# A change to a kernel

A Trainium2 kernel in Tile. Each change is traced through the code before it is run; then its result is given, and at the end why.

## The inputs

From the reference program:

~~~python
D_MODEL = 1024
BATCH = 1
SEQ = 512
DEPTH = 2
MIX_HALF = D_MODEL // 2
GMLP_GROUPS = 4
GMLP_DIM = MIX_HALF // GMLP_GROUPS
GMLP_CHUNK = 128
HGRN_HEADS = 4
HGRN_DK = 128
HGRN_DV = MIX_HALF // HGRN_HEADS
HGRN_CHUNK = 32
A_WIDTH = GMLP_GROUPS * GMLP_DIM
B_KWIDTH = HGRN_HEADS * HGRN_DK
B_VWIDTH = HGRN_HEADS * HGRN_DV
MIX_SPLITS = (A_WIDTH, A_WIDTH, B_KWIDTH, B_KWIDTH, B_VWIDTH, B_VWIDTH)
MIX_IN = 2 * A_WIDTH + 2 * B_KWIDTH + 2 * B_VWIDTH
MIX_OUT = A_WIDTH + B_VWIDTH
RWKV_HEAD = 64
RWKV_HEADS = D_MODEL // RWKV_HEAD
RWKV_DECAY_LORA = 64
RWKV_AAA_LORA = 64
RWKV_GATE_LORA = 128
D_FF = ((8 * D_MODEL // 3 + 127) // 128) * 128
N_EXPERTS = 8
TOP_K = 2
D_FF_EXPERT = D_FF // 2
N_EVEN = (DEPTH + 1) // 2
N_ODD = DEPTH // 2
RMS_EPS = 1e-6
LN_EPS = 1e-5
GN_EPS = 64e-5
F32 = jnp.float32
kernel_name = 'hybrid_gmlp_hgrn2_rwkv7_moe'
_first_inputs = setup_inputs
_narrow_inputs = setup_inputs
~~~

The reference program's inputs, by name, type and shape:

~~~text
x: float32 [1, 512, 1024]
norm_mix_g: float32 [2, 1024]
norm_ffn_g: float32 [2, 1024]
norm_out_g: float32 [1024]
mix_w_in: float32 [1, 1024, 3072]
mix_w_out: float32 [1, 1024, 1024]
gmlp_norm_g: float32 [1, 4, 128]
gmlp_w_s: float32 [1, 4, 128, 128]
gmlp_b_s: float32 [1, 4, 128]
hgrn_lb_logits: float32 [2, 512]
hgrn_onorm_g: float32 [1, 128]
ffn_w_gate: float32 [1, 1024, 2816]
ffn_w_up: float32 [1, 1024, 2816]
ffn_w_down: float32 [1, 2816, 1024]
rwkv_mix: float32 [1, 6, 1024]
rwkv_w_r: float32 [1, 1024, 1024]
rwkv_w_k: float32 [1, 1024, 1024]
rwkv_w_v: float32 [1, 1024, 1024]
rwkv_w_o: float32 [1, 1024, 1024]
rwkv_w0: float32 [1, 1024]
rwkv_w1: float32 [1, 1024, 64]
rwkv_w2: float32 [1, 64, 1024]
rwkv_a0: float32 [1, 1024]
rwkv_a1: float32 [1, 1024, 64]
rwkv_a2: float32 [1, 64, 1024]
rwkv_g1: float32 [1, 1024, 128]
rwkv_g2: float32 [1, 128, 1024]
rwkv_k_k: float32 [1, 1024]
rwkv_k_a: float32 [1, 1024]
rwkv_r_k: float32 [1, 16, 64]
rwkv_ln_g: float32 [1, 1024]
rwkv_ln_b: float32 [1, 1024]
moe_router: float32 [1, 1024, 8]
moe_router_b: float32 [1, 8]
moe_w_gate: float32 [1, 8, 1024, 1408]
moe_w_up: float32 [1, 8, 1024, 1408]
moe_w_down: float32 [1, 8, 1408, 1024]
~~~

## The kernel

This version passes the check below. Parts that the changes do not touch are left out, as marked.

~~~python
from contextlib import ExitStack
import numpy as np
import concourse.bass as bass
import concourse.tile as tile
from concourse import mybir
F32 = mybir.dt.float32
F32R = mybir.dt.float32r
F16 = mybir.dt.float16
BF16 = mybir.dt.bfloat16
U32 = mybir.dt.uint32
I32 = mybir.dt.int32
AF = mybir.ActivationFunctionType
OP = mybir.AluOpType
PS = bass.MemoryType.PSUM
T = 512
D = 1024
KD = D // 128
NTT = T // 128
C = 64
NCH = T // C
# ... lines 21 to 34 left out
def lay_out(i):
# ... lines 36 to 55 left out
    o["w_k"] = _ws(i["rwkv_w_k"][0])
    o["w_rk"] = i["rwkv_w_r"][0].reshape(KD, 128, D)
    o["w_vk"] = i["rwkv_w_v"][0].reshape(KD // 2, 2, 128, 2, 512).transpose(3, 0, 2, 1, 4)
# ... lines 59 to 82 left out
class Trunk:
    def __init__(self, ctx, tc, I):
        self.ctx, self.tc, self.nc, self.I = ctx, tc, tc.nc, I
        nc = self.nc
        self.consts = ctx.enter_context(tc.tile_pool(name="consts", bufs=1))
        self.wp = ctx.enter_context(tc.tile_pool(name="weights", bufs=3))
# ... lines 89 to 122 left out
        self.indr = c.tile([128, KD, 2], F32, name="indr")
        nc.vector.tensor_mul(self.indr, self.ind2[:, None, :].to_broadcast([128, KD, 2]),
                             self.vec[:, VEC["r_k"], None].to_broadcast([128, KD, 2]))
        self.bon = c.tile([128, NTT, 16], F32, name="bon")
        self.eps_gn = c.tile([128, 1], F32, name="eps_gn")
        nc.gpsimd.memset(self.eps_gn, 64e-5)
        nc.scalar.activation(self.bon[:, 0, 0:1], self.eps6, AF.Copy)
    def load_h(self, pool, src):
        self.hp = pool
        self.h = [pool.tile([128, T], F32, name=f"h{k}", bufs=1) for k in range(KD)]
        for k in range(KD):
            (self.nc.sync if k % 2 else self.nc.scalar).dma_start(self.h[k], src[k])
    def v(self, name, j=0):
        s = VEC[name]
        return self.vec[:, s.start + j:s.start + j + 1]
    def ps(self):
        return self.psp.tile([128, 512], F32, name="ps")
    def t(self):
        return self.tmp.tile([128, T], F32, name="tmp", bufs=5)
    def raw_w(self, src):
        kt, m = src.shape[1], src.shape[2]
        raw = self.wp.tile([128, 1024], F32, name="wraw", bufs=3)[:, :kt * m]
        self.nc.sync.dma_start(raw, src.rearrange("p k c -> p (k c)"))
        return raw
    def weight(self, src):
        return self.split_w(self.raw_w(src), src.shape[1])
    def split_w(self, raw, kt):
        nc = self.nc
        n = raw.shape[1]
        hi = self.wp.tile([128, 1024], F32R, name="whi", bufs=2)[:, :n]
        lo = self.wp.tile([128, 1024], F32R, name="wlo", bufs=2)[:, :n]
        nc.scalar.activation(hi, raw, AF.Copy)
        nc.vector.tensor_sub(lo, raw, hi.bitcast(F32))
        return hi.rearrange("p (k c) -> p k c", k=kt), lo.rearrange("p (k c) -> p k c", k=kt)
    def split(self, pool, src, name, bufs):
        nc = self.nc
        hi, lo = (pool.tile([128, T], F32R, name=name, bufs=2 * bufs) for _ in range(2))
        nc.scalar.activation(hi, src, AF.Copy)
        nc.vector.tensor_sub(lo, src, hi.bitcast(F32))
        return hi, lo
    def mm_w(self, ps, w, x, k0, ktot, order=None):
        nc = self.nc
        hi, lo = w
        for m, j in enumerate(order or range(hi.shape[1])):
            k = k0 + m
# ... lines 168 to 174 stand in the diff
        for b in range(nb):
            hi, lo = self.weight(src[b])
            for j in range(nk):
                k = b * nk + j
                xh, xl = x[k]
                for i, ps in enumerate(pss):
                    s = slice(i * 128, (i + 1) * 128)
                    nc.tensor.matmul(ps, xh[:, s], hi[:, j], start=(k == 0), stop=False)
                    nc.tensor.matmul(ps, xh[:, s], lo[:, j], start=False, stop=False)
                    nc.tensor.matmul(ps, xl[:, s], hi[:, j], start=False, stop=(k == nb * nk - 1))
    def square(self, parts, k):
        sq = self.t()
        self.nc.scalar.activation(sq, self.h[k], AF.Square)
        if k:
            self.nc.gpsimd.tensor_add(sq, sq, parts.pop())
        parts.append(sq)
    def rms_stats(self, parts):
        nc = self.nc
        ps = self.ps()
        for i in range(NTT):
            nc.tensor.matmul(ps[:, i:i + 1], parts[0][:, i * 128:(i + 1) * 128], self.mean_col, start=True, stop=True)
        return self.rsqrt(ps[:, :NTT], self.eps6, "rms")
    def rsqrt(self, ms, eps, name):
        nc = self.nc
        n = ms.shape[1]
        s = self.small.tile([128, n], F32, name=name + "s")
        nc.scalar.activation(s, ms, AF.Sqrt, bias=eps[:, 0:1])
        r = self.small.tile([128, n], F32, name=name + "r")
        nc.vector.reciprocal(r, s)
        return r
    def bcast_rows(self, r, out=None):
        nc = self.nc
        rh = self.small.tile([128, NTT], F32R, name="rh")
        nc.vector.tensor_copy(rh, r)
        rl = self.small.tile([128, NTT], F32, name="rl")
        nc.vector.tensor_sub(rl, r, rh.bitcast(F32))
        ps = self.ps()
        for m, z in enumerate((rh.bitcast(F32), rl)):
            d = self.tmp.tile([128, T], F32R, name="tmp", bufs=5)
            for i in range(NTT):
                nc.vector.tensor_scalar(d[:, i * 128:(i + 1) * 128], self.ident, z[:, i:i + 1], None, op0=OP.mult)
            nc.tensor.matmul(ps, self.ones_r, d, start=(m == 0), stop=(m == 1))
        if out is None:
            out = self.hp.tile([128, T + 1], F32, name="rB", bufs=1)[:, 1:]
        nc.scalar.activation(out, ps, AF.Copy)
        return out
    def scaled(self, gname, k, pair):
        hi, lo = pair
        g = self.v(gname, k)
        self.nc.scalar.activation(hi, self.h[k], AF.Copy, scale=g)
        self.nc.vector.scalar_tensor_tensor(lo, self.h[k], g, hi.bitcast(F32), op0=OP.mult, op1=OP.subtract)
        return hi, lo
    def next_pair(self):
        return [self.xgp.tile([128, T + 1], F32R, name="xg", bufs=2 * KD) for _ in range(2)]
    def even_mixer(self):
        nc, tc, I = self.nc, self.tc, self.I
        with ExitStack() as ctx:
# ... lines 232 to 234 left out
            for k in range(KD):
                xg.append(self.scaled("g_mix0", k, [p.tile([128, T], F32R, name="xg", bufs=2 * KD) for _ in range(2)]))
# ... lines 237 to 239 left out
            for hh in range(4):
                pfs.append(self.ps())
                self.mm_w(pfs[hh], self.weight(I["w_f"][hh]) if hh else first, xg, 0, KD)
# ... lines 243 to 268 left out
            scanm = p.tile([128, NCH, C], F32, name="scanm")
# ... lines 270 to 277 left out
            for hh in range(4):
# ... lines 279 to 282 left out
                kk = p.tile([128, NCH, C], F32, name="kk", bufs=4)
                nc.vector.tensor_scalar(kk, f.rearrange("p (c s) -> p c s", c=NCH), -1.0, 1.0, op0=OP.mult, op1=OP.add)
# ... lines 285 to 287 left out
                b3 = b.rearrange("p (c s) -> p c s", c=NCH)
                bc = self.t()
                bc3 = bc.rearrange("p (c s) -> p c s", c=NCH)
                nc.vector.tensor_sub(bc3, b3, b3[:, :, C // 2 - 1:C // 2].to_broadcast([128, NCH, C]))
                ro = p.tile([128, NCH], F32, name="rho", bufs=4)
                nc.vector.tensor_add(ro[:, :NCH - 1], bc3[:, :NCH - 1, C - 1], b3[:, 1:, C // 2 - 1])
                nc.scalar.activation(ro[:, :NCH - 1], ro[:, :NCH - 1], AF.Exp)
                en = self.t()
                nc.scalar.activation(en, bc, AF.Exp, scale=-1.0)
                ep = p.tile([128, NCH, C], F32, name="ep", bufs=4)
                nc.scalar.activation(ep, bc3, AF.Exp)
                nc.vector.tensor_mul(kk, kk, en.rearrange("p (c s) -> p c s", c=NCH))
                k2 = p.tile([128, NCH - 1, C], F32, name="ks", bufs=4)
                nc.vector.tensor_mul(k2, kk[:, :NCH - 1], ro[:, :NCH - 1, None].to_broadcast([128, NCH - 1, C]))
                qd.append(ep)
                kd.append(kk)
                ks.append(k2)
                rho.append(ro)
            for hh in range(4):
                pq = self.ps()
                self.mm_w(pq, self.weight(I["w_q"][hh]), xg, 0, KD)
                q = self.t()
                nc.vector.tensor_mul(q, pq, rB)
                nc.scalar.activation(q, q, AF.Silu)
                nc.vector.tensor_mul(qd[hh], qd[hh], q.rearrange("p (c s) -> p c s", c=NCH))
            pi = [self.ps() for _ in range(NTT)]
            self.mm_x(pi, I["w_i"], xg)
            vi = []
            for i in range(NTT):
                t = p.tile([128, 512], F32, name="tm", bufs=9)
                nc.scalar.activation(t, pi[i], AF.Copy, scale=r[:, i:i + 1])
                vi.append(t)
            sm = []
            for hp in range(2):
# ... lines 322 to 324 left out
                for a in range(2):
                    for c in range(NCH):
# ... lines 327 to 332 left out
            for hh in range(4):
# ... lines 334 to 340 left out
                kst.append(kt)
            po = [self.ps() for _ in range(NTT)]
            R = [None] * 4
            us = []
            def unit_u(g):
                pu = self.ps()
                self.mm_w(pu, self.weight(I["w_u"][g]), xg, 0, KD)
# ... lines 348 to 350 left out
                us.append(u)
            for c in range(NCH):
# ... lines 353 to 355 left out
                if c < NCH - 1:
                    pinc = self.ps()
                for hh in range(4):
# ... lines 359 to 364 left out
                    if c < NCH - 1:
# ... lines 366 to 376 left out
            for i in range(NTT):
# ... lines 378 to 382 left out
                oz.append(o)
# ... lines 384 to 390 left out
            pv = [self.ps() for _ in range(NTT)]
            self.mm_x(pv, I["w_v"], xg)
            vn = []
            mv = p.tile([128, NTT * 4, 2], F32, name="mv", bufs=1)
            for i in range(NTT):
                t = p.tile([128, 512], F32, name="tm", bufs=9)
                nc.scalar.activation(t, pv[i], AF.Gelu_apprx_tanh, scale=r[:, i:i + 1])
                for g in range(4):
                    st = p.tile([128, 6], F32, name="bn", bufs=4)
                    nc.vector.bn_stats(st, t[:, g * 128:(g + 1) * 128])
                    nc.vector.bn_aggr(mv[:, i * 4 + g], st)
                vn.append(t)
# ... lines 403 to 409 left out
            for hh in range(4):
                pz = self.ps()
                self.mm_w(pz, self.weight(I["w_z"][hh]), xg, 0, KD)
# ... lines 413 to 432 left out
            for n in range(KD):
                ps = self.ps()
                self.mm_w(ps, self.weight(I["w_mo"][n]), y, 0, KD, (4, 5, 6, 7, 0, 1, 2, 3))
                nc.vector.tensor_add(self.h[n], self.h[n], ps)
                self.ahead("g_ffn0", n, 0)
    def ahead(self, gname, n, o):
# ... lines 439 to 441 left out
        self.xw.append(self.next_pair())
# ... lines 443 to 445 left out
        self.xg.append([z[:, o:o + T] for z in self.xw[n]])
        self.scaled(gname, n, self.xg[n])
        self.square(self.parts, n)
    def dense_ffn(self):
        nc, tc, I = self.nc, self.tc, self.I
        with ExitStack() as ctx:
# ... lines 452 to 454 left out
            def gate_up(n):
                pg, pu = self.ps(), self.ps()
                self.mm_w(pg, self.weight(I["ffn_g"][n]), xg, 0, KD)
                if n == 0:
                    self.r = self.rms_stats(self.parts)
                self.mm_w(pu, self.weight(I["ffn_u"][n]), xg, 0, KD)
# ... lines 461 to 463 left out
            first.append(gate_up(1))
            for n in range(22):
# ... lines 466 to 472 left out
                y.append(self.split(p, u, "y", 22))
            for n in range(KD):
                ps = self.ps()
                for k0, k1 in ((0, 8), (8, 16), (16, 22)):
                    self.mm_w(ps, self.weight(I["ffn_d"][n, :, k0:k1]), y, k0, 22)
                nc.vector.tensor_add(self.h[n], self.h[n], ps)
                self.ahead("g_mix1", n, 1)
    def rwkv(self, hpool):
        nc, tc, I = self.nc, self.tc, self.I
        NH = 2
        self.ht_d = tc.dram_tile([NTT, 128, D], F32, name="ht_d")
        v_d = tc.dram_tile([T, D], F32, name="v_d")
        kbt_d = tc.dram_tile([NCH, NH, 128, 512], F32, name="kbt_d")
        L, Rt = "left", "right"
        pool = lambda st, name, side: st.enter_context(tc.tile_pool(name=name, bufs=1, side=side, reuse_waits="tile"))
        DEC = float(np.exp(-0.5))
        omm, omka, msk, eps_gn = self.omm, self.omka, self.msk, self.eps_gn
        s_xs, s_xn, s_kb, s_ca, s_xk = (ExitStack() for _ in range(5))
# ... lines 491 to 507 left out
        def keep_rows(i):
            for b in range(2):
# ... lines 510 to 512 left out
                t = xkp.tile([128, T + 1], F32R, name="xk", bufs=16).bitcast(F32)[:, :T]
# ... lines 514 to 518 left out
        def hidden_mm(ws, prev):
            ps = []
            for prev in (prev,):
                hi, lo = ws[prev]
                p_ = self.ps()
                o = 1 - prev
                for k in range(KD):
                    xh, xl = hg[k]
                    nc.tensor.matmul(p_, hi[:, k], xh[:, o:o + T], start=(k == 0), stop=False)
                    nc.tensor.matmul(p_, hi[:, k], xl[:, o:o + T], start=False, stop=False)
                    nc.tensor.matmul(p_, lo[:, k], xh[:, o:o + T], start=False, stop=(k == KD - 1))
                ps.append(p_)
            return ps
        def hidden(ps):
            ts = []
            for prev in (0, 1):
                t = self.t()
                nc.vector.tensor_mul(t, ps[prev], rB[:, 1 - prev:1 - prev + T])
                ts.append(t)
# ... lines 538 to 554 left out
        scanm = cap.tile([128, NCH, C], F32, name="scanm")
        nc.gpsimd.memset(scanm, 1.0)
        nc.gpsimd.memset(scanm[:, :, 0:1], 0.0)
        xkp = pool(s_xk, "xk", Rt)
        xn = []
        for k in range(KD):
# ... lines 561 to 563 left out
            xn.append(t)
# ... lines 565 to 575 left out
        def mixed(i, k, pair):
            t = self.t()
            if i == 3:
                nc.scalar.activation(t, xn[k][:, :T], AF.Copy, scale=self.v("mix", i * 8 + k))
            else:
                nc.vector.tensor_scalar(t, xn[k][:, :T], self.v("mix", i * 8 + k), None, op0=OP.mult)
            x = self.t()
            nc.vector.scalar_tensor_tensor(x, xn[k][:, 1:], omm[:, i * 8 + k:i * 8 + k + 1], t,
                                           op0=OP.mult, op1=OP.add)
            hi, lo = pair
            nc.scalar.activation(hi, x, AF.Copy)
            nc.gpsimd.tensor_sub(lo, x, hi.bitcast(F32))
            return hi, lo
        def stream(i, k):
            return mixed(i, k, xs())
        cum = [cap.tile([128, T], F32, name="cum", bufs=KD) for _ in range(KD)]
        al = {n: cap.tile([128, T], F32, name="al", bufs=KD) for n in range(KD)}
        ahead = stream(0, 0)
        hi2, lo2 = self.weight(I["wa2"])
        for n in range(KD):
            for q, dst, b in ((0, cum, "w0"), (1, al, "a0")):
                s = slice(64 * q, 64 * q + 64)
                p_ = self.ps()
                nc.tensor.matmul(p_, hi2[s, n], wa[0][s], start=True, stop=False)
                nc.tensor.matmul(p_, hi2[s, n], wa[1][s], start=False, stop=False)
                nc.tensor.matmul(p_, lo2[s, n], wa[0][s], start=False, stop=True)
                last = nc.scalar.activation(dst[n], p_, AF.Sigmoid, bias=self.v(b, n))
            nc.vector.tensor_tensor_scan(cum[n], scanm.rearrange("p c s -> p (c s)"), cum[n], 0.0, OP.mult, OP.add)
        t = hidden(h2)
        nc.scalar.activation(t, t, AF.Sigmoid)
        dual = self.consts.tile([128, 2 * T], F32R, name="dual")
        gh = [dual[:, :T], dual[:, T:]]
        nc.scalar.activation(gh[0], t, AF.Copy)
        nc.vector.tensor_sub(gh[1], t, gh[0].bitcast(F32))
        for i in range(NTT):
            keep_rows(i)
        hpool.close()
        s_r = ExitStack()
        rp = pool(s_r, "rwkv", L)
        def after(ins, pre):
            tc.add_manual_dep(ins.ins, pre.ins.name, mybir.DependencyInfo(mybir.DependencyClass.NoSync,
                              mybir.DependencyReason.DATA), reason="one table set at a time")
            return ins
        PE = rp.tile([128, KD, NCH], F32, name="pe")
        KBt = kbp.tile([128, KD, NTT, 4, C], F32, name="KB")
        KB = [KBt[:, n] for n in range(KD)]
        xk = []
        P = [z.rearrange("p (i e s) -> p i e s", i=NTT, e=2) for z in cum]
        RK = [rp.tile([128, NTT, 4, C], F32, name="RK", bufs=KD) for _ in range(KD)]
        pr = [self.ps() for _ in range(KD)]
        for k in range(KD):
            xh, xl = stream(0, k) if k else ahead
            hi, lo = (z[:, 0] for z in self.weight(I["w_rk"][k:k + 1].rearrange("k p c -> p k c")))
            for n in range(KD):
                s = slice(n * 128, (n + 1) * 128)
                nc.tensor.matmul(pr[n], hi[:, s], xh, start=(k == 0), stop=False)
                nc.tensor.matmul(pr[n], hi[:, s], xl, start=False, stop=False)
                nc.tensor.matmul(pr[n], lo[:, s], xh, start=False, stop=(k == KD - 1))
            xk.append(mixed(2, k, [xkp.tile([128, T + 1], F32R, name="xk", bufs=16)[:, :T] for _ in range(2)]))
        for n in range(KD):
            ip = KB[n][:, :, 1:3].rearrange("p i e s -> p i (e s)")
            ex = after(nc.scalar.activation(ip, cum[n].rearrange("p (i s) -> p i s", i=NTT), AF.Exp, scale=DEC), last)
            ex = after(nc.scalar.activation(cum[n], cum[n], AF.Exp, scale=-DEC), last)
            nc.gpsimd.tensor_copy(PE[:, n], cum[n].rearrange("p (c s) -> p c s", c=NCH)[:, :, C - 1])
        for n in range(KD):
            nc.vector.tensor_mul(RK[n][:, :, 0:4:3], pr[n].rearrange("p (i e s) -> p i e s", i=NTT, e=2), P[n])
        bon = self.bon
        prods, rns = {}, {}
        def key1(n):
# ... lines 645 to 651 stand in the diff
            hi, lo = xs()
            nc.scalar.activation(hi, sq, AF.Copy)
            nc.gpsimd.tensor_sub(lo, sq, hi.bitcast(F32))
            nc.scalar.activation(t, al[n], AF.Identity, scale=self.v("k_a", n), bias=omka[:, n:n + 1])
            nc.vector.tensor_mul(t, t, pk)
            nc.vector.tensor_mul(kb[:, :, 0:4:3], t.rearrange("p (i e s) -> p i e s", i=NTT, e=2), kb[:, :, 1:3])
            prods[n] = hi, lo
        def key2(n):
            pq = self.ps()[:8, :128]
            for m, z in enumerate(prods.pop(n)):
                for i in range(NTT):
                    nc.tensor.matmul(pq, ind8[:, i], z[:, i * 128:(i + 1) * 128], start=(m + i == 0),
                                     stop=(m == 1 and i == NTT - 1))
            rn = cap.tile([8, 128], F32, name="rn", bufs=2)
            nc.vector.tensor_scalar(rn, pq, 1e-24, None, op0=OP.max)
            after(nc.scalar.activation(rn, rn, AF.Sqrt), ex)
            nc.vector.reciprocal(rn, rn)
            rh, rl = (cap.tile([8, 128], F32R, name="rr", bufs=4) for _ in range(2))
# ... lines 670 to 683 stand in the diff
            kk = RK[n][:, :, 1:3].rearrange("p i e s -> p i (e s)")
            pb = self.ps()
            for i in range(NTT):
                for m in range(2):
                    nc.tensor.matmul(pb[:, i * 128:(i + 1) * 128], sel8[:, i], rn[m], start=(m == 0), stop=(m == 1))
            nc.vector.tensor_mul(kk, kk, pb.rearrange("p (i s) -> p i s", i=NTT))
            (nc.gpsimd if n < KD - 2 else nc.vector).tensor_mul(a, a, kk)
            nc.vector.tensor_mul(kb[:, :, 1:3], kb[:, :, 1:3], al[n].rearrange("p (i e s) -> p i e s", i=NTT, e=2))
            nc.vector.tensor_mul(RK[n][:, :, 1:3, 1:], RK[n][:, :, 1:3, 1:], P[n][:, :, :, :C - 1])
        def flip(c, hf):
# ... lines 694 to 700 stand in the diff
                nc.gpsimd.tensor_mul(s_, blk, PE[:, n4, c:c + 1].to_broadcast([128, 4, 128]))
            return s_
        def flop(c, hf, s_):
            pt = self.ps()
            for j in range(4):
                nc.tensor.transpose(pt[:, j * 128:(j + 1) * 128], s_[:, j], self.ident)
            kt = self.t()
            nc.scalar.activation(kt, pt, AF.Copy)
            nc.sync.dma_start(kbt_d[c, hf], kt)
        def v_mm(b, kp, pv, w, xs_):
            hi, lo = w
            for j in range(2):
                k = 2 * kp + j
                xh, xl = xs_[j]
# ... lines 715 to 721 stand in the diff
                if i % 2 and not b:
                    nc.vector.tensor_copy(t, pv[i])
                else:
                    nc.scalar.activation(t, pv[i], AF.Copy)
                nc.sync.dma_start(v_d[i * 128:(i + 1) * 128, b * 512:(b + 1) * 512], t)
        xv = []
        def v_prep(k):
            if k < 2:
                pair = [cap.tile([128, T], F32R, name="al", bufs=KD) for _ in range(2)]
            elif k < 4:
                pair = [cap.tile([128, T], F32R, name="cum", bufs=KD) for _ in range(2)]
            else:
                pair = [xkp.tile([128, T + 1], F32R, name="xk", bufs=16)[:, :T] for _ in range(2)]
            xv.append(mixed(3, k, pair))
        for n in range(KD):
# ... lines 737 to 764 stand in the diff
        s_sc, s_inv = ExitStack(), ExitStack()
        scp = pool(s_sc, "scores", L)
        xvp = pool(s_inv, "xv", Rt)
        BS = [[None] * NCH for _ in range(NH)]
        AK = [[None] * NTT for _ in range(NH)]
        NT, XA = [None] * 2, [None] * 2
        flat = "p i e s -> p (i e s)"
        AKt = {}
        for th in range(2):
            for hf in range(NH):
                for i in (2 * th, 2 * th + 1):
                    AKt[hf, i] = scp.tile([128, 4, 2, C], F32, name="ak", bufs=8)
        for th in range(2):
            XA[th] = [scp.tile([128, 2, 16, 32], F32, name="X", bufs=2), None]
        for th in range(2):
            XA[th][1] = scp.tile([128, 2, 16, 32], F32, name="A21", bufs=2)
        def scores(th):
            X, A21 = XA[th]
            for hf in range(NH):
                for c in range(4 * th, 4 * th + 4):
                    e, i = c % 2, c // 2
                    bs = scp.tile([128, 4, 2, C], F32, name="bs", bufs=16)
                    if e == 0:
                        AK[hf][i] = AKt[hf, i]
                    ak = AK[hf][i]
                    nat = slice(64 * e, 64 * e + 64)
                    q0 = 64 * (1 - e)
                    lo, hi = slice(q0, q0 + 32), slice(q0 + 32, q0 + 64)
                    ps = [self.ps().rearrange("p (h t) -> p h t", h=4) for _ in range(2)]
                    for j in range(4):
                        for b in range(2):
                            q = slice(64 * b, 64 * b + 64)
                            blk = lambda z: z[hf * 4 + j].rearrange(flat)[q, c * 128:(c + 1) * 128]
                            nc.tensor.matmul(ps[b][:, j], blk(KB), blk(RK), start=True, stop=True)
                    hs = slice(hf * 8, hf * 8 + 8)
                    for b in range(2):
                        h_ = slice(hf * 8 + b, hf * 8 + 8, 2)
                        mb = msk[:, 0:1, :].to_broadcast([128, 4, C])
                        ma = msk[nat, 1:2, :].to_broadcast([64, 4, C])
                        nc.scalar.activation(X[lo, i % 2, h_], ps[b][lo, :, lo], AF.Copy)
                        nc.scalar.activation(X[hi, i % 2, h_], ps[b][hi, :, hi], AF.Copy)
                        nc.scalar.activation(A21[lo, i % 2, h_], ps[b][lo, :, hi], AF.Copy)
                        if th:
                            nc.scalar.activation(bs[:, :, b], ps[b][:, :, 64 * e:64 * e + 64], AF.Copy)
                            nc.scalar.activation(ak[nat, :, b], ps[b][nat, :, q0:q0 + 64], AF.Copy)
                        else:
                            nc.vector.tensor_mul(bs[:, :, b], ps[b][:, :, 64 * e:64 * e + 64], mb)
                            nc.vector.tensor_mul(ak[nat, :, b], ps[b][nat, :, q0:q0 + 64], ma)
                    BS[hf][c] = bs.rearrange("p a b t -> p (a b) t")
                    if th:
                        for z, j, qs in ((BS[hf][c], 0, (0, 1)), (ak.rearrange("p a b t -> p (a b) t"), 1, (e,))):
                            for q in qs:
                                z_ = z[64 * q:64 * q + 64]
                                nc.gpsimd.affine_select(z_, z_, pattern=[[0, 8], [1, C]], base=-j, channel_multiplier=-1,
                                                        compare_op=OP.is_ge, fill=0.0)
                    if e:
                        AK[hf][i] = AK[hf][i].rearrange("p a b t -> p (a b) t")
                    yield
        NN = [None] * 2
        def invert(th):
            X = XA[th][0].rearrange("p i h t -> p (i h) t")
            sq = lambda: xsp.tile([128, 32, 32], F32, name="xs", bufs=2)
            A = sq()
            nc.vector.transpose(A, X.rearrange("p n t -> p t n"))
            N = sq()
            nc.vector.memset(N, 0.0)
            nc.vector.memset(N.rearrange("p a b -> p (a b)")[:, 0:1024:33], -1.0)
            for j in range(31):
                m, w = 31 - j, j + 1
                t = A[:, :w, :m].rearrange("p b a -> p a b")
                nc.vector.tensor_mul(t, A[:, j + 1:, j:j + 1].to_broadcast([128, m, w]),
                                     N[:, j:j + 1, :w].to_broadcast([128, m, w]))
                nc.vector.tensor_sub(N[:, j + 1:, :w], N[:, j + 1:, :w], t)
                yield
            NTc = sq()
            nc.vector.transpose(NTc.rearrange("p n t -> p t n"), N)
            NNc = scp.tile([128, 32, 32], F32, name="X", bufs=2)
            nc.vector.transpose(NNc.rearrange("p n s -> p s n"), N.rearrange("p t s -> p s t"))
            NN[th] = NTc, NNc
            yield
        def run(g, n=99):
            for _ in range(n):
                if next(g, "end") == "end":
                    return
        def merge(th):
            NTc, NNc = NN[th]
            nt = ntp.tile([128, 32, 64], F32, name="nt", bufs=2)
            for q in range(2):
                a, b = slice(64 * q, 64 * q + 32), slice(64 * q + 32, 64 * q + 64)
                nc.gpsimd.memset(nt[b, :, :32], 0.0)
                nc.scalar.activation(nt[b, :, 32:], NTc[b], AF.Copy)
                nc.vector.tensor_copy(nt[a, :, :32], NTc[a])
            NT[th] = nt
            A21 = XA[th][1].rearrange("p i h t -> p (i h) t")
            G = [self.t().rearrange("p (n s) -> p n s", n=16) for _ in range(2)]
            S_ = [(b, e) for b in range(2) for e in range(2)]
            part = {e: (slice(64 - 64 * e, 96 - 64 * e), slice(96 - 64 * e, 128 - 64 * e)) for e in range(2)}
            pg = {k: self.ps().rearrange("p (n s) -> p n s", n=16) for k in S_}
            for b, e in S_:
                lo, hi = part[e]
                for n in range(16):
                    nc.tensor.matmul(pg[b, e][hi, n], A21[lo, 16 * b + n], NNc[lo, 16 * b + n], start=True, stop=True)
                nc.scalar.activation(G[b][hi], pg[b, e][hi], AF.Copy)
            pm = {k: self.ps().rearrange("p (n s) -> p n s", n=16) for k in S_}
            for b, e in S_:
                lo, hi = part[e]
# ... lines 871 to 908 stand in the diff
        Sb = [sp.tile([128, KD, 128], F32, name="S", bufs=2) for _ in range(2)]
        for j in range(2):
            for q in range(2):
                nc.gpsimd.memset(Sb[j][64 * q:64 * q + 64, :, 64 - 64 * q:128 - 64 * q], 0.0)
        SP = [[None] * NCH for _ in range(NH)]
        st = {}
        def step1(hf, c):
            e, i = c % 2, c // 2
            nat, opp = slice(64 * e, 64 * e + 64), slice(64 * (1 - e), 64 * (1 - e) + 64)
            vu = sp.tile([128, 512], F32, name="vu", bufs=3)
            nc.sync.dma_start(vu[nat], v_d[c * 64:(c + 1) * 64, hf * 512:(hf + 1) * 512])
            kt = None
            if c < NCH - 1:
                kt = sp.tile([128, 512], F32, name="kt", bufs=3)
                nc.sync.dma_start(kt, kbt_d[c, hf])
            pyz = self.ps()
            if c:
                for j in range(4):
                    n = hf * 4 + j
                    nc.tensor.matmul(pyz[:, j * 128:(j + 1) * 128], RK[n].rearrange(flat)[:, c * 128:(c + 1) * 128],
                                     Sb[(c - 1) % 2][:, n], start=(j == 0), stop=False, skip_group_check=True)
            for hd in range(8):
                hs = slice(hd * 64, hd * 64 + 64)
                nc.tensor.matmul(pyz[opp, hs], AK[hf][i][nat, hd], vu[nat, hs], start=(c == 0 and hd == 0), stop=False,
                                 skip_group_check=True)
            z = self.t()
            nc.scalar.activation(z[opp], pyz[opp], AF.Copy)
            st[hf] = e, i, nat, opp, vu, kt, pyz, z
        def step2(hf, c):
            e, i, nat, opp, vu, kt, pyz, z = st[hf]
            pu = self.ps()
            for hd in range(8):
                hs = slice(hd * 64, hd * 64 + 64)
                nc.tensor.matmul(pu[opp, hs], NT[i // 2][opp, (i % 2) * 16 + hf * 8 + hd], z[opp, hs], start=True, stop=True)
            nc.vector.tensor_copy(vu[opp], pu[opp])
        def step3(hf, c):
            e, i, nat, opp, vu, kt, pyz, z = st[hf]
            if c == NCH - 1:
                return
            n4 = slice(hf * 4, hf * 4 + 4)
            pst = self.ps()[:, :256].rearrange("p (n v) -> p n v", n=4)
            for hd in range(8):
                j, q = divmod(hd, 2)
                nc.tensor.matmul(pst[64 * q:64 * q + 64, j], kt[:, hd * 64:hd * 64 + 64], vu[:, hd * 64:hd * 64 + 64],
                                 start=True, stop=True)
# ... lines 954 to 961 left out
            if c < NCH - 2:
                s_ = SP[hf][c + 1] = sp.tile([128, 4, 64], F32, name="SP", bufs=2)
                for q in range(2):
                    d = slice(64 * q, 64 * q + 64)
                    nc.gpsimd.tensor_mul(s_[d], S[d, n4, d], PE[d, n4, c + 1:c + 2].to_broadcast([64, 4, 64]))
        def step4(hf, c):
            e, i, nat, opp, vu, kt, pyz, z = st[hf]
# ... lines 969 to 972 left out
            if e == 0:
                if i < 2:
                    Y[i, hf] = sp.tile([128, 512], F32, name="Y", bufs=4)
# ... lines 976 to 1008 left out
        def steps(c):
            for f in (step1, step2, step3, step4):
                for hf in range(NH):
                    f(hf, c)
        def steps(c, g=None):
            for f in (step1, step2, step3, step4):
                for hf in range(NH):
                    f(hf, c)
                    if g:
                        run(g, 1)
        for c in range(4):
            steps(c, inv)
        run(inv)
        merge(1)
        lng, lnb = (scp.tile([128, D], F32, name="X", bufs=2) for _ in range(2))
        for j, z in enumerate((lng, lnb)):
            src = I["ln_gb"]
            nc.sync.dma_start(z, bass.AP(tensor=src.tensor, offset=src.offset + j * D, ap=[[0, 128], [1, D]]))
        g2 = [scp.tile([128, D], F32R, name="A21", bufs=2) for _ in range(2)]
# ... lines 1028 to 1030 left out
        def half(a):
            out = []
            for m in range(KD // 2):
# ... lines 1034 to 1039 left out
                for n in (2 * m, 2 * m + 1):
# ... lines 1041 to 1044 left out
                    out.append((z[:, 0], z[:, 1]))
            return out
        held, raws, yy = {}, {}, {}
        order = [(b, kp) for b in range(2) for kp in range(KD // 2)]
        def out_mm(hf, pss, done):
            for m, (b, kp) in enumerate(order[::-1] if hf else order):
                if not (hf and m < 2):
                    if not (hf and m < 3):
                        raws[b, kp] = self.raw_w(I["w_oo"][b, kp])
                    held[b, kp] = self.split_w(raws[b, kp], 2)
                hi, lo = held[b, kp]
                for j in range(2):
                    yh, yl = yy[hf][2 * kp + j]
                    first, last = m % 4 == 0 and j == 0, m % 4 == 3 and j == 1
                    for a in range(2):
                        s = slice(a * 128, a * 128 + 128)
                        for z, w, f, l in ((yh, hi, first, False), (yh, lo, False, False), (yl, hi, False, last)):
# ... lines 1062 to 1075 left out
        for c in range(4, NCH):
# ... lines 1077 to 1096 left out
    def open_mw(self):
        st = ExitStack()
        self.mw = st.enter_context(self.tc.tile_pool(name="moew", bufs=1, side="left", reuse_waits="tile"))
        self.eraw = []
        self.mw_close = st.close
# ... lines 1102 to 1105 left out
    def moe(self, out, rw, stop=False):
        nc, tc, I = self.nc, self.tc, self.I
# ... lines 1108 to 1110 left out
        st = ExitStack()
        def pool(name, side, **kw):
            return st.enter_context(tc.tile_pool(name=name, bufs=1, side=side, reuse_waits="tile", **kw))
        def w_load(j):
            raw = self.mw.tile([128, 1024], F32, name="eraw", bufs=MW)
            nc.sync.dma_start(raw, I["e_w"][j // NP, j % NP])
            self.eraw.append(raw)
        banks = lambda n: [self.ps() for _ in range(n)]
# ... lines 1119 to 1121 left out
        kp = pool("keep", Rt)
        p = pool("moe", Rt)
        ht = [kp.tile([128, D], F32, name="ht", bufs=NTT) for _ in range(NTT)]
# ... lines 1125 to 1132 left out
        oB = self.bcast_load(kp, I["rows"], D, D, "oB")
# ... lines 1134 to 1165 left out
        small = lambda name, *s, dt=F32: kp.tile([128, *s], dt, name=name)
# ... lines 1167 to 1174 left out
        def route(hf, X0, X1, Z, pss):
            h2 = slice(2 * hf, 2 * hf + 2)
            for a in range(2):
# ... lines 1178 to 1185 left out
                for b, Xb in enumerate((X0, X1)):
# ... lines 1187 to 1233 left out
            for a in range(2):
# ... lines 1235 to 1240 left out
                x16.append(x)
# ... lines 1242 to 1256 left out
        if stop:
# ... lines 1258 to 1260 left out
            st.close()
# ... lines 1262 to 1300 left out
        for c0, c1_ in zip(cuts, cuts[1:]):
            while c0 < c1_:
                n = min(128, c1_ - c0)
                tiles.append((c0, n))
                c0 += n
        def pieces(e):
            o = []
            for j, (s, n) in enumerate(tiles):
                a, b = max(s, e * CAP), min(s + n, (e + 1) * CAP)
                if a < b:
                    o.append((j, a - s, a - e * CAP, b - a))
            return o
        xes = {}
        def gather(e):
# ... lines 1315 to 1333 left out
            if e == NE - 1:
                for j, (c, n) in enumerate(LAST_ROWS):
# ... lines 1336 to 1353 left out
        def take(j):
            prepare(j + AHEAD)
            return conv.pop(j)
# ... lines 1357 to 1361 left out
        fss = kp.tile([128, NTT, 2], F32, name="fss")
        zo = {}
        def emit_rows(e, b):
            done = []
            for j, (s, n) in enumerate(tiles):
                if e * CAP < s + n <= (e + 1) * CAP:
# ... lines 1368 to 1370 left out
                    if e == NE - 1 and b:
                        yh, yl = (spare(F32R) for _ in range(2))
# ... lines 1373 to 1381 left out
            elif e == NE - 1:
                for i in range(NTT):
                    last(i, 0, came[i])
                for i in range(NTT):
                    t = self.ps()
                    for m, (j, n, y) in enumerate(done):
                        nc.tensor.matmul(t, back[:n, j, i * 128:(i + 1) * 128], y[:n], start=(m == 0),
                                         stop=(m == len(done) - 1))
                    last(i, b, t)
        def spare(dt=F32):
            return self.mw.tile([128, 1024], dt, name="eraw", bufs=MW)[:, :512]
        def last(i, b, t):
# ... lines 1394 to 1406 left out
        def combine(t, i, b, w, pre=None):
            hs = ht[i][:, b * 512:(b + 1) * 512]
            op = nc.vector.scalar_tensor_tensor(hs, t, w, hs, op0=OP.mult, op1=OP.add)
            if pre is not None:
                tc.add_manual_dep(op.ins, pre.ins.name, mybir.DependencyInfo(mybir.DependencyClass.NoSync,
# ... lines 1412 to 1415 left out
        def rows(u_op):
            while len(came) > (2 if todo else 0):
                t, k, i, b = came.pop(0)
                combine(t, i, b, early[:, 1, i:i + 1] if k else src[:, 0, 1, i:i + 1], u_op)
            for _ in range(2):
                if todo:
                    k, i, b = todo.pop(0)
                    came.append((fetch(k, i, b, NE - 2), k, i, b))
        gather(0)
        for e in range(NE):
            xe = xes.pop(e)
            hh = q.tile([128, 2, FF, CAP], F16, name="hh", bufs=2)
            for f in range(FF):
                ps = []
                for a in range(2):
                    w = take(e * NP + 2 * f + a)
                    ps.append(self.ps()[:, :CAP])
# ... lines 1433 to 1463 left out
        st.close()
# ... lines 1465 to 1477 left out
    def overflow(self, ht, oh, wgt, ovf, cnti, x16, isx, oB, out):
        nc, tc, I = self.nc, self.tc, self.I
        top = nc.values_load(cnti[0:1, NE:NE + 1], min_val=0, max_val=T)
        with tc.If(top > CAP):
            with tc.tile_pool(name="over", bufs=1, side="left") as p:
# ... lines 1483 to 1489 left out
                xg = [p.tile([128, T], F32, name="xg", bufs=KD) for _ in range(KD)]
# ... lines 1491 to 1508 left out
    def over_expert(self, e, p, xg, go, ht):
        nc, I = self.nc, self.I
        hid = []
        for f in range(FF):
# ... lines 1513 to 1522 left out
            hid.append(y)
        po = [[self.ps() for _ in range(2)] for _ in range(NTT)]
# ... lines 1525 to 1538 left out
def trunk(tc, I, out, stages=("mix", "ffn", "rwkv", "moe")):
# ... lines 1540 to 1579 left out
~~~

## The check

Each version is built for the chip and then run in the instruction-level simulator with its race detector on. The run must end, and the outputs must be finite and agree with the reference within bounds. A version can fail by a data race, a semaphore race, a deadlock, NaN or inf, wrong values, a read of memory that it has not written, or a refusal by the build. The simulator fills memory that was never written with NaN and refuses most reads of bytes that still belong to an earlier tile. Tile gives a tile its slot at its first write; tiles of one tag take their slots in the order in which the code first writes them, while other ready work may be reordered; a deadlock over slots is found when the kernel is built. The race detector takes semaphore waits and drains, with what follows from them, as order. Queue order serves between TensorE's matmuls and transposes, except in the row-tile case below; on another engine it does not order a compute instruction's write after an earlier compute instruction's read, whatever the distance. It also counts as data races, when nothing orders them, two engines on one PSUM bank and 32-partition quadrant, reads included; two matmuls from different row tiles of one tiling mode into one bank and quadrant; and two Pool instructions in which different Q7 cores both read or both write the same 16 partitions, the cores being counted from each operand's start partition. A wait on an engine's compute instruction covers its earlier compute instructions. Most reads of SBUF or PSUM bytes last written under another tensor's name are refused, padding included.

## Change 1, to the kernel above

~~~diff
--- before.py
+++ after.py
@@ -168,7 +168,8 @@
             xh, xl = x[k0 + j]
             nc.tensor.matmul(ps, hi[:, j], xh, start=(k == 0), stop=False)
             nc.tensor.matmul(ps, hi[:, j], xl, start=False, stop=False)
-            nc.tensor.matmul(ps, lo[:, j], xh, start=False, stop=(k == ktot - 1))
+            last = nc.tensor.matmul(ps, lo[:, j], xh, start=False, stop=(k == ktot - 1))
+        return last
     def mm_x(self, pss, src, x):
         nc = self.nc
         nb, nk = src.shape[0], src.shape[2]
@@ -645,7 +646,7 @@
             kb, kk = KB[n], RK[n][:, :, 1:3].rearrange("p i e s -> p i (e s)")
             pk = self.ps()
             pk3 = pk.rearrange("p (i s) -> p i s", i=NTT)
-            self.mm_w(pk, self.weight(I["w_k"][n]), xk, 0, KD)
+            mmk[n] = self.mm_w(pk, self.weight(I["w_k"][n]), xk, 0, KD)
             nc.scalar.activation(kk, pk3, AF.Copy, scale=self.v("k_k", n))
             sq, t = self.t(), self.t()
             nc.scalar.activation(sq.rearrange("p (i s) -> p i s", i=NTT), kk, AF.Square)
@@ -670,14 +671,17 @@
             nc.vector.tensor_copy(rh, rn)
             nc.vector.tensor_sub(rl, rn, rh.bitcast(F32))
             rns[n] = rh, rl
-        def bonus(n):
-            pq = self.ps()[:, :8].rearrange("p (i h) -> p i h", i=NTT)
+        zs, mmk = {}, {}
+        def bonus_z(n):
             z = self.t().rearrange("p (i e s) -> p i e s", i=NTT, e=2)
             for e in range(2):
                 nc.gpsimd.tensor_mul(z[:, :, e], RK[n][:, :, 3 * e], KB[n][:, :, 3 * e])
-            z = z.rearrange("p i e s -> p (i e s)")
+            zs[n] = z.rearrange("p i e s -> p (i e s)")
+        def bonus(n, pre):
+            z = zs.pop(n)
+            pq = self.ps()[:, :8].rearrange("p (i h) -> p i h", i=NTT)
             for i in range(NTT):
-                nc.tensor.matmul(pq[:, i], z[:, i * 128:(i + 1) * 128], self.indr[:, n], start=True, stop=True)
+                after(nc.tensor.matmul(pq[:, i], z[:, i * 128:(i + 1) * 128], self.indr[:, n], start=True, stop=True), pre)
             nc.scalar.activation(bon[:, :, 2 * n:2 * n + 2], pq, AF.Copy)
         def key3(n):
             rn, kb, a = rns.pop(n), KB[n], al[n].rearrange("p (i s) -> p i s", i=NTT)
@@ -694,7 +698,7 @@
             n4 = slice(hf * 4, hf * 4 + 4)
             s_ = self.t().rearrange("p (n t) -> p n t", n=4)
             blk = KBt[:, n4].rearrange("p n i e s -> p n (i e s)")[:, :, c * 128:(c + 1) * 128]
-            if hf:
+            if hf == 0 and c % 2:
                 for j in range(4):
                     nc.scalar.activation(s_[:, j], blk[:, j], AF.Copy, scale=PE[:, 4 * hf + j, c:c + 1])
             else:
@@ -715,7 +719,8 @@
                 for i in range(NTT):
                     s = slice(i * 128, (i + 1) * 128)
                     for x, w_, st, sp in ((xh, hi, k == 0, False), (xh, lo, False, False), (xl, hi, False, k == KD - 1)):
-                        nc.tensor.matmul(pv[i], x[:, s], w_[:, j], start=st, stop=sp)
+                        last = nc.tensor.matmul(pv[i], x[:, s], w_[:, j], start=st, stop=sp)
+            return last
         def v_out(b, pv):
             for i in range(NTT):
                 t = self.t()
@@ -737,28 +742,42 @@
             if n >= KD - 3:
                 v_prep(n - KD + 3)
             key1(n)
+            bonus_z(n)
             if n:
-                bonus(n - 1)
+                bonus(n - 1, mmk[n])
             if n > 1:
                 key2(n - 2)
             if n > 2:
                 key3(n - 3)
         pv = [self.ps() for _ in range(NTT)]
+        hf0 = iter(range(NCH - 1))
+        pend = []
+        def hf0_flips(n):
+            for c in [c for _, c in zip(range(n), hf0)]:
+                pend.append((c, flip(c, 0)))
+                if len(pend) > 1:
+                    c, s_ = pend.pop(0)
+                    flop(c, 0, s_)
         v_prep(3)
-        v_mm(0, 0, pv, self.weight(I["w_vk"][0, 0]), xv[0:2])
+        m = v_mm(0, 0, pv, self.weight(I["w_vk"][0, 0]), xv[0:2])
         key2(KD - 2)
-        bonus(KD - 1)
+        bonus(KD - 1, m)
         v_prep(4)
         key3(KD - 3)
+        hf0_flips(2)
         v_mm(0, 1, pv, self.weight(I["w_vk"][0, 1]), xv[2:4])
         key2(KD - 1)
         v_prep(5)
         key3(KD - 2)
         v_prep(6)
+        hf0_flips(2)
         v_mm(0, 2, pv, self.weight(I["w_vk"][0, 2]), xv[4:6])
         key3(KD - 1)
         v_prep(7)
+        hf0_flips(2)
         v_mm(0, 3, pv, self.weight(I["w_vk"][0, 3]), xv[6:8])
+        hf0_flips(1)
+        flop(pend[0][0], 0, pend[0][1])
         v_out(0, pv)
         s_xk.close()
         s_ca.close()
@@ -871,38 +890,42 @@
                 for n in range(16):
                     nc.tensor.matmul(pm[b, e][lo, n], G[b][hi, n], nt[hi, 16 * b + n, 32:], start=True, stop=True)
                 nc.scalar.activation(nt[lo, 16 * b:16 * b + 16, 32:], pm[b, e][lo], AF.Copy)
-        fl = [(c, hf) for c in range(NCH - 1) for hf in range(NH)]
-        pend = [(f, flip(*f)) for f in fl[:2]]
-        nf = 2
-        for _ in scores(0):
-            for _ in range(2):
-                if nf < len(fl):
-                    pend.append((fl[nf], flip(*fl[nf])))
-                    nf += 1
-                if pend:
-                    f, s_ = pend.pop(0)
-                    flop(*f, s_)
+        pend = [(0, flip(0, 1))]
+        for c, _ in enumerate(scores(0)):
+            if c < NCH - 2:
+                pend.append((c + 1, flip(c + 1, 1)))
+            if pend:
+                f, s_ = pend.pop(0)
+                flop(f, 1, s_)
         inv = invert(0)
         pv = [self.ps() for _ in range(NTT)]
         pair = lambda: (lambda z: [z[:, 0], z[:, 1]])(xvp.tile([128, 2, T], F32R, name="xv", bufs=2))
         xv = [mixed(3, 0, pair()), mixed(3, 1, pair())]
         w = self.weight(I["w_vk"][1, 0])
         run(inv, 2)
+        def v_next(kp):
+            v_mm(1, kp, pv, vw.pop(), xv[2 * kp:2 * kp + 2])
+            if kp < 3:
+                for k in (2 * kp + 2, 2 * kp + 3):
+                    xv.append(mixed(3, k, pair()))
+                vw.append(self.weight(I["w_vk"][1, kp + 1]))
+        vw = [w]
         for m, _ in enumerate(scores(1)):
-            if m % 2:
-                v_mm(1, m // 2, pv, w, xv[m - 1:m + 1])
-                if m < 7:
-                    xv += [mixed(3, m + 1, pair()), mixed(3, m + 2, pair())]
-                    w = self.weight(I["w_vk"][1, m // 2 + 1])
+            if m in (2, 5):
+                v_next(m // 3)
             run(inv, 3)
+        v_next(2)
+        run(inv)
+        inv = invert(1)
+        run(inv, 4)
+        v_next(3)
         v_out(1, pv)
-        run(inv)
         s_inv.close()
         s_kb.close()
         s_xn.close()
         ntp = pool(s_sc, "nt", L)
         merge(0)
-        inv = invert(1)
+        run(inv, 2)
         s_s = ExitStack()
         sp = s_s.enter_context(tc.tile_pool(name="scan", bufs=1, side=Rt, reuse_waits="tile"))
         Y = {}
~~~

### Trace

1. The hunks in order.
- `mm_w` returns its last matmul.
- `key1` stores that in `mmk[n]`.
- `bonus` is split. `bonus_z(n)` writes a `tmp` tile `z` on GpSimd. `bonus(n, pre)` reads it on TensorE, with a NoSync edge to `pre`.
- `flip` uses ScalarE for `hf == 0` with odd `c`, and GpSimd otherwise.
- `v_mm` returns its last matmul.
- The key loop calls `bonus_z(n)` directly after `key1(n)`. The seven `hf = 0` flips move into the first `v_mm` sequence. Tags touched: `tmp` (5 slots) and `ps`.
- The `scores(0)` loop keeps the `hf = 1` flips only. The `v_mm(1, ·)` calls are rescheduled through `v_next`. `invert(1)` starts earlier (tags `xs`, `X`, `xv`, `whi`, `wlo`).

2. Names. `mmk` is assigned after `def key1` but before the first call, so the closure resolves. `last` in `mm_w` and `v_mm` is local. The outer `last` used by `after(..., last)` is unchanged.

3. Data for `bonus_z(n)`. It reads `RK[n][:, :, 3*e]`, written by the `tensor_mul` into `0:4:3` before the loop. It reads `KB[n][:, :, 3*e]`, written in `key1(n)` by `tensor_mul(kb[:, :, 0:4:3], ...)`. `key3` later writes only `1:3`. Both `e` are written, so all 512 columns of `z` are filled, and all operands are in SBUF as GpSimd requires.

4. Can the longer life of `z` close a `tmp` cycle? Trip n allocates `sq`, `t`, `z`, plus two tiles in `v_prep` for n ≥ 5. `z(n-1)` is released by matmuls that follow `mm_w` of `key1(n)`. That `mm_w` needs `xk`, weights and a bank, but no `tmp`. At n = 6 the sequence is z5, t, x, sq, t, z6. At worst z6 waits for z5, whose readers wait on `mmk[6]`. For z7, `bonus(7, m)` follows `v_mm(0,0)`, which needs `xv[0:2]`, made at n = 5 and 6. One held slot leaves four. The edges to `mmk[n]` point backwards in program order, and z5's readers, though written after z6, need a bank and no further `tmp` slot, so no cycle forms here.

5. Are the `hf = 0` flip sources ready? `flip(c, 0)` reads `KBt[:, 0:4]`, finished by `key3(0..3)` at n = 3..6. `PE` is written before the loop. The first `hf0_flips` comes after `key3(5)`, and Tile tracks these reads.

6. The iterator. `zip(range(n), hf0)` exhausts `range` first, so no `c` is lost.
- Call 1: flips 0, 1; flop 0.
- Call 2: flips 2, 3; flops 1, 2.
- Call 3: flips 4, 5; flops 3, 4.
- Call 4: flip 6; flop 5.
- The final line flops 6.

So `kbt_d[0..6, 0]` is fully written, and `step1` loads only `c < NCH - 1`.

7. `tmp` and PSUM during those flips. One `s_` stays pending across up to four `mixed` allocations. After s1 come t, x, t, x, s2, and then `flop(1)` allocates `kt`. Is s1 stuck? Its readers are the transposes into `pt`, which need a bank and no `tmp` slot. The four `mixed` tiles drain into their `xk` pairs. Those pairs take slots that `key1(7)` has released (16 slots, 8 new tiles for k = 4..7). On PSUM, `pv` holds four banks, and `pq`, `pb` and `pt` are short-lived. The definition of `psp` is left out. `pr` shows eight live tiles of the tag. With `pv` held, the others must take freed slots, if slots come from a free pool and not a strict ring, as is likely. Each `pt` is drained by one ScalarE copy, so banks keep returning.

8. The ScalarE branch reads `PE[:, 4*hf + j, c:c+1]` with hf = 0, giving n = 0..3, the same heads as `n4`. The GpSimd branch with `n4 = 4:8` scales by `PE[:, n4, c]`. Both compute the same product, on all 128 partitions from partition 0.

9. The `scores(0)` loop yields 8 times. `pend` starts with flip 0. Trips c = 0..5 add flips 1..6 and flop 0..5. Trip 6 flops 6, and trip 7 finds `pend` empty. All seven `kbt_d[·, 1]` are written.

10. `v_next`. m = 2 gives kp = 0 and m = 5 gives kp = 1; kp = 2 and 3 are explicit. `xv[2kp:2kp+2]` holds `mixed(3, 2kp)` and `mixed(3, 2kp+1)`. The weights are `w_vk[1, kp]`, and `start` is at k = 0 and `stop` at k = 7. The `xv` tag has 2 slots, and each new pair waits for the preceding `v_mm`, which is earlier in the code. One weight is held while `whi`/`wlo` have 2 slots each. `v_out` follows kp = 3.

11. Generator counts. `invert` yields 32 times. 2 + 8×3 = 26, and `run(inv)` finishes `invert(0)`. `invert(1)` gets 4 + 2 trips. `steps` offers 32 more, and `run(inv)` ends it before `merge(1)`.

12. Does the earlier `invert(1)` close a slot cycle? The `xs` tag has 2 slots. `invert(0)` allocates A0, N0 and NTc0. NTc0 takes A0's slot and is held until `merge(0)` reads it. N0 is released after the two transposes, so A1 takes that slot. N1 then needs the NTc0 slot, which waits on `merge(0)`: `activation(nt[b,:,32:], NTc[b])` on ScalarE and `tensor_copy(nt[a,:,:32], NTc[a])` on VectorE. Before the change these were written before N1. Now they are written after `memset(N, 0.0)`.

13. What do those copies wait on? They write `nt` in `ntp`, opened on the left after `s_inv`, `s_kb` and `s_xn` close. If `nt` reuses `xv`, `xn` or `KB` bytes, it waits on `v_mm(1,3)`, the `mixed` calls and `scores(1)`. All the `mixed` calls are traced by `v_next(2)`, before `invert(1)`. `v_mm(1,3)` needs only those and its weight. None of this depends on N1. The copies carry a different tag, and ready work may be reordered, so they can run while the memset waits for its slot.

14. Where does `xsp` come from? Its definition is left out. The printed `xs()` and the stack `s_xs` suggest a long-lived pool, but this is not shown. The call `sq()` passes `bufs=2`. No printed close of `s_xs` lies in the changed region. Allocation of N1 now falls before three pool closes and the opening of `ntp`. The printed lines show no barrier there; `reuse_waits="tile"` names per-tile waits.

15. A1's source `X` of `XA[1]` is complete after `scores(1)`. NNc0 takes the `X` slot freed by the A0 transpose, as before. NNc1 is still allocated after `merge(0)`. `v_out(1)` with `b = 1` uses ScalarE only, so it does not queue behind VectorE.

16. Weighing. Counts, indices and accumulation flags all agree. The riskiest new access is `memset(N, 0.0)` of `invert(1)`. In code order it needs a slot that only later-written `merge(0)` copies release. Since those copies do not depend on N1 and may be reordered ahead of it, the slot can be freed. A deadlock at build is the one remaining possibility, if the pool opening is held behind N1, and no printed line forces that. The forecast is a pass, with a slot deadlock as the second outcome.

Verdict before the run: it passes the check (chance of passing: 66 in 100).

### Result

The version passed the check.

## Why change 1 passed

A near version produced NaN or inf:

~~~text
NonfiniteError: kbt_d_4250 has 65536 nan elements, 100%
~~~

From that version to this one:

~~~diff
--- before.py
+++ after.py
@@ -754,5 +754,5 @@
         pend = []
         def hf0_flips(n):
-            for c in [c for c, _ in zip(hf0, range(n))]:
+            for c in [c for _, c in zip(range(n), hf0)]:
                 pend.append((c, flip(c, 0)))
                 if len(pend) > 1:
@@ -779,5 +779,4 @@
         hf0_flips(1)
         flop(pend[0][0], 0, pend[0][1])
-        v_out(0, pv)
         v_out(0, pv)
         s_xk.close()
~~~

The most fragile place is the shared iterator `hf0 = iter(range(NCH - 1))`. It holds c = 0..6 and is drawn by `hf0_flips(2)` three times and `hf0_flips(1)` once, 7 draws with none to spare. The deciding rule is in the code: `zip` draws from its arguments left to right and stops at the first empty one. In `zip(range(n), hf0)`, `range(n)` runs out first and `hf0` is not touched again. The flips are therefore 0,1 / 2,3 / 4,5 / 6, the in-call flops cover 0..5, and `flop(pend[0][0], 0, pend[0][1])` covers 6.

The near version has `zip(hf0, range(n))`, which draws one more c and discards it. The first call yields 0, 1 and drops 2; the second yields 3, 4 and drops 5; the third yields 6; the fourth yields nothing. `kbt_d[2, 0]` and `kbt_d[5, 0]` are never written. The other difference, a second `v_out(0, pv)`, writes the same values to `v_d` again and does not touch `kbt_d`. `step1` loads `kbt_d[c, hf]` for every `c < NCH - 1`. One slice is 128 × 512 = 65536 elements, which matches the message: `kbt_d_4250 has 65536 nan elements, 100%`. The load is likely that of c = 2, the first missing slice; the message does not name c.

On a chip. No chip run of this version is shown, and a pass in the simulator leaves that open.

The trace in hindsight. The forecast was right. Step 6 decided it: it found that `range` is exhausted first and counted all seven `kbt_d[·, 0]` writes. Step 11 counts the 32 draws of `steps` rightly but is false in "`run(inv)` ends it": `invert(1)` has 32 − 6 = 26 yields left, so `steps` ends it and `run(inv)` finds it spent. Step 7 is false in its list of `tmp` tiles: the `kt` of `flop(0)` comes directly after s1, so the order is s1, kt, t, x, t, x, s2. Step 7 also rested on the left-out `psp` and an inferred free pool. Steps 12 to 14 rested on the left-out `xsp` and on a guess about pool opening. The result settles the doubt of step 16: the build found no slot deadlock over N1.

To carry over. When a change spreads unrolled work over several calls through one shared iterator, list the indices each call draws, including any that `zip` takes and discards. Match them against every slice of the DRAM tile that is loaded later.
